# A change to a kernel

A Trainium2 kernel in Tile. Each change is traced through the code before it is run; then its result is given, and at the end why.

## The inputs

From the reference program:

~~~python
D_MODEL = 2048
BATCH = 1
SEQ = 256
DEPTH = 1
CONV_WIDTH = D_MODEL // 2
DW_CONV_SIZE = 31
SG_WIDTH = D_MODEL // 2
SG_CHUNK = 128
SG_GROUPS = 8
SG_GROUP_DIM = SG_WIDTH // SG_GROUPS
N_HEADS = D_MODEL // 128
N_KV_GROUPS = 4
HEADS_PER_GROUP = N_HEADS // N_KV_GROUPS
HEAD_DIM = D_MODEL // 32
CMP_BLOCK = 32
CMP_STRIDE = 16
CMP_HIDDEN = 4 * HEAD_DIM
SLC_BLOCK = 64
SLC_TOP_N = 16
WINDOW = 512
NSA_Q_BLOCK = 64
D_FF = 5632
FFN_CONV_SIZE = 3
A_IN = 2 * CONV_WIDTH
B_IN = 2 * SG_WIDTH
Q_IN = N_HEADS * HEAD_DIM
KV_IN = 6 * N_KV_GROUPS * HEAD_DIM
NSA_GATE_IN = 3 * N_HEADS
MERGE_IN = 3 * D_MODEL
N_IN = A_IN + B_IN + Q_IN + KV_IN + NSA_GATE_IN + MERGE_IN
EPS = 1e-6
NEG = -1e30
FORCE = 1e4
kernel_name = "hybrid_conformer_gmlp_nsa_block"
~~~

The reference program's inputs, by name, type and shape:

~~~text
x: float32 [1, 256, 2048]
norm_mix_pre: float32 [1, 2048]
norm_mix_post: float32 [1, 2048]
norm_ffn_pre: float32 [1, 2048]
norm_ffn_post: float32 [1, 2048]
w_in: float32 [1, 2048, 12848]
conv_a_w: float32 [1, 31, 1024]
conv_a_b: float32 [1, 1024]
ln_a_g: float32 [1, 1024]
ln_a_b: float32 [1, 1024]
w_a_out: float32 [1, 1024, 2048]
ln_b_g: float32 [1, 1024]
ln_b_b: float32 [1, 1024]
sg_w: float32 [1, 8, 128, 128]
sg_b: float32 [1, 8, 128]
w_b_out: float32 [1, 1024, 2048]
cmp_pe_k: float32 [1, 32, 64]
cmp_w1_k: float32 [1, 32, 64, 256]
cmp_w2_k: float32 [1, 256, 64]
cmp_pe_v: float32 [1, 32, 64]
cmp_w1_v: float32 [1, 32, 64, 256]
cmp_w2_v: float32 [1, 256, 64]
w_c_out: float32 [1, 1024, 2048]
w_o: float32 [1, 2048, 2048]
w_up: float32 [1, 2048, 11264]
ffn_conv_w: float32 [1, 3, 11264]
ffn_conv_b: float32 [1, 11264]
w_down: float32 [1, 5632, 2048]
~~~

## The kernel

This version passes the check below. Parts that the changes do not touch are left out, as marked.

~~~python
from collections import deque
from contextlib import ExitStack
import concourse.bass as bass
import concourse.tile as tile
from concourse import mybir
from concourse._compat import with_exitstack
F32 = mybir.dt.float32
R = mybir.dt.float32r
AF = mybir.ActivationFunctionType
ALU = mybir.AluOpType
AX = mybir.AxisListType
PSUM = bass.MemoryType.PSUM
D = 2048
T = 256
KT = 16
FF = 5632
NFT = FF // 128
EPS = 1e-6
EARLY = [(0, 1), (2, 3), (4, 5), (6, 7), (8, 9), (11, 12), (13, 14), (15, 16), (17, 18), (19, 20)]
PLAIN = [*range(22, 33), 10, 21, *range(33, NFT)]
MADE = [(0, 2), (0, 4), (0, 6), (0, 8), (1, 1), (1, 3), (1, 5), (1, 7)]
BA, BB, BC, BG = 2100, 2200, 2200, 2500
PR = 1000
NW0, _ = 9, 6
S1, S2, S3 = 6, 12, 14
TINY = 1e-30
NEG = -1e30
C_NMP, C_NFP, C_CW, C_CB, C_LG, C_LB, C_PK, C_PV, C_FW, C_FB = 0, 16, 32, 280, 288, 296, 304, 320, 336, 600
N_FP = 688
K_MK, K_CA, K_C1, K_BM, K_KM, K_RJ, K_ID, K_END = 0, 256, 288, 320, 448, 512, 516, 644
@with_exitstack
def block(ctx: ExitStack, tc: tile.TileContext, x, xf, fp, cst, rows, sgw, w1, w2, wf_a, wt_bv, wf_bu, wf_c,
          wt_vs, wf_q, wt_g, wt_p, wt_o, wf_up, wt_dn, wt_dq, out):
    nc = tc.nc
    V, S, PE, G = nc.vector, nc.scalar, nc.tensor, nc.gpsimd
    PZ = ctx.enter_context(tc.tile_pool(name="pz", bufs=1))
    P0 = ctx.enter_context(tc.tile_pool(name="p0", bufs=1))
    PS = ctx.enter_context(tc.tile_pool(name="ps", bufs=4, space=PSUM))
    marks = set()
    PB = {}
    def banks(single, double):
        if PB:
            PB["ctx"].close()
        PB["ctx"] = ctx.enter_context(ExitStack())
        PB["pool"] = PB["ctx"].enter_context(tc.tile_pool(name=f"pb{single}{len(marks)}", bufs=single, space=PSUM))
        PB["double"] = double
    def bank(shape, name):
        return PB["pool"].tile(shape, F32, tag="bg", name=name)
    def two_banks(shape, name):
        return PB["pool"].tile(shape, F32, tag="bg2", bufs=PB["double"], name=name)
    def row(i0, n):
        return bass.AP(tensor=rows.tensor, offset=rows.offset + i0, ap=[[0, 128], [1, n]])
    bg = deque()
    debt = [0.0]
    def pump(ns):
        debt[0] = min(debt[0], 0.0) + ns if not bg else debt[0] + ns
        while bg and debt[0] > 0:
            try:
                debt[0] -= next(bg[0])
            except StopIteration:
                bg.popleft()
    uid = [0]
    behind = []
    def fetch(src, n):
        uid[0] += 1
        raw = P0.tile([128, 1024], F32, tag="wraw", bufs=5, name=f"wraw{uid[0]}")
        fetched[0] = nc.sync.dma_start(raw[:, :n], src).ins
        return raw
    fetched = [None]
    def split2(raw):
        hi = P0.tile([128, 1024], R, tag="whi", bufs=4, name="s" + raw.name)
        lo = P0.tile([128, 1024], R, tag="wlo", bufs=4, name="r" + raw.name)
        for c in (slice(0, 512), slice(512, 1024)):
            with chained():
                a = S.activation(hi[:, c], raw[:, c], AF.Copy)
                v = V.tensor_sub(lo[:, c], raw[:, c], hi[:, c].bitcast(F32))
            chain[:] = [a.ins, v.ins]
        return hi, lo
    chain = []
    def chained():
        order = ExitStack()
        for ins in chain:
            order.enter_context(tc.issue_after(ins))
        return order
    def piece(src, n, into=None):
# ... lines 86 to 89 left out
        else:
            hi = P0.tile([128, 1024], R, tag="whi", bufs=4, name=f"whi{uid[0]}")
            lo = P0.tile([128, 1024], R, tag="wlo", bufs=4, name=f"wlo{uid[0]}")
# ... lines 93 to 101 left out
    def granule(src):
        return [piece(src[:, a:a + 1024], 1024) for a in (0, 1024)]
    def ftile(src, mov):
        hs = granule(src)
        ps = PS.tile([128, 2, T], F32, tag="acc", name=f"ps{uid[0]}")
        mm_f(ps, hs, mov)
        return ps
    def mm_f(ps, ws, mov):
        for run in lumps(ps, ws, mov):
            run()
    def lumps(ps, ws, mov, t=None):
        ts = slice(0, T) if t is None else slice(t * 128, t * 128 + 128)
        n = 8 * len(ws)
        m = 8 if n > 8 else 7
        def h(ks):
            for k in ks:
                c = (k % 8) * 128
                ins = PE.matmul(ps[:, :, ts], lhsT=ws[k // 8][0][:, c:c + 128], rhs=mov[:, k, :, ts],
                                start=(k == 0 and not t), stop=(k == n - 1), skip_group_check=t is not None).ins
            return ins
        def l(ks):
            for k in ks:
                c = (k % 8) * 128
                ins = PE.matmul(ps[:, 1, ts], lhsT=ws[k // 8][1][:, c:c + 128], rhs=mov[:, k, 0, ts], start=False,
                                stop=False, skip_group_check=True).ins
            return ins
        return [lambda: h(range(m)), lambda: l(range(n)), lambda: h(range(m, n))]
    pe_last = [None]
    def in_line(work, *args):
        with tc.issue_after(pe_last[0]):
            pe_last[0] = work(*args)
    def mm_t(ps, xh, xl, hi, lo, first, last):
        PE.matmul(ps, lhsT=xh, rhs=hi, start=first, stop=False)
        PE.matmul(ps, lhsT=xh, rhs=lo, start=False, stop=False)
        return PE.matmul(ps, lhsT=xl, rhs=hi, start=False, stop=last).ins
    def until(name):
        while name not in marks:
            try:
                debt[0] -= next(bg[0])
            except StopIteration:
                bg.popleft()
    def mark(name):
        marks.add(name)
        yield 0
    T1 = {}
    def fsum(ps, dst, scale=1.0, rb=None):
        t1 = T1["pool"].tile([128, T], F32, tag="q", bufs=T1["bufs"], name=f"t1_{uid[0]}")
        with tc.high_priority(offset=int(PR)):
            S.activation(t1, ps[:, 1], AF.Copy)
            V.tensor_add(t1 if rb is not None else dst, ps[:, 0], t1)
            if rb is not None:
                V.scalar_tensor_tensor(dst, t1, scale, rb, op0=ALU.mult, op1=ALU.mult)
    act_last = [None]
    def rsqrt(pool, var, n, nm):
        if n == T:
            y, t = q1("rsy" + nm), q1("rst" + nm)
        else:
            y = pool.tile([128, n], F32, tag=f"rs_y{n}", bufs=2, name="rsy" + nm)
            t = pool.tile([128, n], F32, tag=f"rs_t{n}", bufs=2, name="rst" + nm)
        act_last[0] = S.activation(y, var, AF.Sqrt).ins
        V.reciprocal(y, y)
        V.tensor_mul(t, y, y)
        V.scalar_tensor_tensor(t, t, -0.5, var, op0=ALU.mult, op1=ALU.mult)
        V.scalar_tensor_tensor(y, t, 1.5, y, op0=ALU.add, op1=ALU.mult)
        return y
    PZ.tile([128, 112], F32, name="fill")
    fps = PZ.tile([128, N_FP], F32, name="fps")
    idn = P0.tile([128, 128], F32, name="idn")
    P1c = ExitStack()
    P1 = P1c.enter_context(tc.tile_pool(name="p1", bufs=1))
    T1["pool"], T1["bufs"] = P1, 12
    def q1(name, shape=(128, T)):
        return P1.tile(list(shape), F32, tag="q", bufs=12, name=name)
    def s16(pool, shape, dt, name):
        return pool.tile(shape, dt, tag="s16", bufs=1 if pool is P0 else 3, name=name)
    def s8(shape, dt, name):
        return P1.tile(shape, dt, tag="s8", bufs=4, name=name)
    xt = s16(P1, [128, KT, T], F32, "xt")
    raws = []
    def xin(a, b, queue=nc.sync):
        with ExitStack() as after:
            if a >= 4:
                after.enter_context(tc.issue_after(fetched[0]))
            fetched[0] = queue.dma_start(xt[:, a:b], xf[:, a:b]).ins
    xin(0, 1, S)
    S.dma_start(fps[:, 0:C_CW], fp[:, 0:C_CW])
    xin(1, 2, S)
    raws.append(fetch(wt_bv[0, :, 0:512], 512))
    nc.sync.dma_start(raws[0][:, 512:], wt_bv[0, :, 512:])
    raws.append(fetch(wt_bv[1], 1024))
    for k in range(2, 5):
        if k % 2 == 0:
            xin(k, k + 2)
        raws.append(fetch(wt_bv[k], 1024))
    warm = PZ.tile([128, 1], F32, name="warm")
    G.memset(warm, 1.0)
# ... lines 198 to 200 left out
    wz = P1.tile([128, 512], mybir.dt.bfloat16, tag="q", bufs=12, name="wz")
    G.memset(wz, 1.0)
    wp0 = PS.tile([128, 512], F32, tag="acc", name="warm0")
    for i in range(int(NW0)):
        PE.matmul(wp0, lhsT=wz[:, 0:128], rhs=wz, start=True, stop=True)
    cs = P1.tile([128, K_END - 128], F32, name="cs")
    ones = P1.tile([128, 128], F32, name="ones")
    G.memset(ones, 1.0 / 1024)
    def diag(r, nm):
        dg = q1(f"dg{nm}", (128, 128)) if nm[0] == "h" else small(f"dg{nm}", (128, 128))
        return dg, V.tensor_scalar(dg, ident, r, None, op0=ALU.mult).ins
    def norm1(parts, nm, n=1):
        v = PZ.tile([128, n], F32, tag=f"ssv{n}", bufs=4, name="ssv" + nm)
        V.reduce_sum(v, parts, axis=AX.X)
        variance[0] = V.tensor_scalar(v, v, 1.0 / D, EPS, op0=ALU.mult, op1=ALU.add).ins
        return rsqrt(PZ, v, n, nm)
    variance = [None]
    junk = P0.tile([128, 512], mybir.dt.bfloat16, name="junk")
    hT = P0.tile([128, KT, 2, T], R, tag="hT", name="hT")
    def enter(k):
        w = fps[:, C_NMP + k:C_NMP + k + 1]
        with chained():
            a = S.activation(hT[:, k, 0], xt[:, k], AF.Copy, scale=w)
            v = V.scalar_tensor_tensor(hT[:, k, 1], xt[:, k], w, hT[:, k, 0].bitcast(F32), op0=ALU.mult,
                                       op1=ALU.subtract)
        chain[:] = [a.ins, v.ins]
    sq = s8([128, 4, T], F32, "sq")
    def square(k):
        i = k % 3 + 1 if k else 0
        with chained():
            a = S.activation(sq[:, i], xt[:, k], AF.Square)
            if k:
                v = V.tensor_add(sq[:, 0], sq[:, 0], sq[:, i])
                chain[:] = [a.ins, v.ins]
# ... lines 235 to 237 left out
    rh = PZ.tile([128, 2], F32, name="rh")
# ... lines 239 to 258 left out
    def rms_sum():
        ssp = bank([128, 2], "ssp")
        for t in range(2):
            in_line(lambda: PE.matmul(ssp[:, t:t + 1], lhsT=sq[:, 0, t * 128:t * 128 + 128], rhs=ones[:, 0:1],
                                      start=True, stop=True).ins)
        with tc.high_priority(offset=int(PR)):
            v = PZ.tile([128, 2], F32, tag="ssv2", bufs=4, name="ssvx")
            V.tensor_scalar(v, ssp, 1024.0 / D, EPS, op0=ALU.mult, op1=ALU.add)
            r0 = rsqrt(PZ, v, 2, "x")
            V.tensor_scalar(rh, r0, 0.5, None, op0=ALU.mult)
            return r0, [diag(r0[:, t:t + 1], f"h{t}")[0] for t in range(2)]
    def rms_all(dgs):
        rbp = bank([128, T], "rbp")
        for t in range(2):
            in_line(lambda: PE.matmul(rbp[:, t * 128:t * 128 + 128], lhsT=ones, rhs=dgs[t], start=True, stop=True).ins)
        with tc.high_priority(offset=int(PR)):
            S.activation(rb, rbp, AF.Copy, scale=1024.0)
    parts = []
    for k in range(2):
        enter(k)
        parts.append(split2(raws[k]))
    pv = {(cb, t): PS.tile([128, 512], F32, tag="acc", name=f"pv{cb}_{t}") for cb in range(2) for t in range(2)}
    tss = [slice(t * 128, t * 128 + 128) for t in range(2)]
    for k in range(KT):
# ... lines 283 to 302 left out
        if n < KT:
            if n >= 5:
                if n in (6, 8, 10):
                    xin(*{6: (6, 8), 8: (8, 12), 10: (12, 16)}[n])
                raws.append(fetch(wt_bv[n], 1024))
            enter(n)
            parts.append(split2(raws[n]))
            with tc.issue_after(fetched[0]):
                if n == 5:
# ... lines 312 to 320 left out
    def gelus(cb):
        for t in range(2):
            with tc.high_priority(offset=int(PR)):
                S.activation(vb[:, t, cb * 512:cb * 512 + 512], pv[cb, t], AF.Gelu, scale=r0[:, t:t + 1])
# ... lines 325 to 332 left out
    def lnb_gen():
        mv = P1.tile([128, 2, 2], F32, name="mv")
        st = P1.tile([128, 2, 2, 6], F32, name="bst")
# ... lines 336 to 340 left out
        var = P1.tile([128, 2], F32, name="bvar")
# ... lines 342 to 344 left out
        for t in range(2):
            V.tensor_scalar(vb[:, t], vb[:, t], mv[:, t, 0:1], r[:, t:t + 1], op0=ALU.subtract, op1=ALU.mult)
            yield 600
            for c in range(2):
# ... lines 349 to 353 left out
                yield 600
    bg.append(lnb_gen())
    bg.append(mark("vb"))
    G.memset(hb[:, :, 0:30], 0.0)
    At = s16(P1, [128, 8, 2, T], R, "At")
    def conv_gen(i):
        js = (2 * i, 2 * i + 1)
        def w(j, k):
            return fps[:, C_CW + j * 31 + k:C_CW + j * 31 + k + 1]
        for j in js:
            S.activation(ca[:, j], hb[:, j, 30:286], AF.Identity, bias=fps[:, C_CB + j:C_CB + j + 1],
                         scale=w(j, 30))
        for k in range(30):
            for j in js:
                V.scalar_tensor_tensor(ca[:, j], hb[:, j, k:k + T], w(j, k), ca[:, j], op0=ALU.mult,
                                       op1=ALU.add)
                yield 400
    def lna_gen():
        def total(acc, nm):
            ps = bank([128, T], "lnp" + nm)
            PE.matmul(ps, lhsT=ones, rhs=acc, start=True, stop=True)
            return ps
# ... lines 376 to 411 left out
    BUDGET = BA
    for j in range(8):
# ... lines 414 to 422 left out
        if j % 2:
            bg.append(conv_gen(j // 2))
        pump(BUDGET)
    bg.append(lna_gen())
    bg.append(mark("A"))
    BUDGET = BB
    ub = s8([128, 8, T], F32, "ub")
    Bt_box = {}
    def sg_gen(gi):
        ps = bank([128, 2, 128], f"psg{gi}")
        for t in range(2):
            PE.matmul(ps[:, t], lhsT=vb[:, t, gi * 128:gi * 128 + 128], rhs=rsg[:, 0, gi], start=True, stop=True)
        f = q1(f"sgf{gi}", (128, 2, 128))
        V.tensor_add(f, ps, rsg[:, 1, gi][:, None, :].to_broadcast([128, 2, 128]))
        u = ub[:, gi]
        V.tensor_mul(u, u, f.rearrange("p a t -> p (a t)"))
        yield 740
        Bt = Bt_box["t"]
        S.activation(Bt[:, gi, 0], u, AF.Copy)
        V.tensor_sub(Bt[:, gi, 1], u, Bt[:, gi, 0].bitcast(F32))
        yield 350
    Bt_box["t"] = s16(P1, [128, 8, 2, T], R, "Bt")
# ... lines 445 to 455 left out
    BUDGET = BC
# ... lines 457 to 461 left out
    kcb = P1.tile([128, 2, 32], F32, name="kcb")
    vbd = P1.tile([128, 2, 4, 128], F32, name="vbd")
# ... lines 464 to 470 left out
    def cmp_prep(kv):
# ... lines 472 to 474 left out
        for c in range(4):
            tmp = q1(f"bt{kv}{c}", (128, 4, 4, 16))
            G.memset(tmp[:, :, :, 15], 0.0)
            for i in range(4):
                jj = 4 * c + i
                V.tensor_scalar(tmp[:, i, :, 0:15], kd_t[:, kv, :, 2 * jj:2 * jj + 225:16], pe[:, jj:jj + 1], None,
                                op0=ALU.add)
                yield 150
            tf = tmp.rearrange("p i g n -> p i (g n)")
            S.activation(bk[:, 4 * c:4 * c + 4, 0], tf, AF.Copy)
            V.tensor_sub(bk[:, 4 * c:4 * c + 4, 1], tf, bk[:, 4 * c:4 * c + 4, 0].bitcast(F32))
            yield 350
    def cmp_gen(kv):
# ... lines 488 to 508 left out
        hid = P1.tile([128, 2, 64], F32, tag="hid", bufs=2, name=f"hid{kv}")
        for h in range(2):
            th = P1.tile([128, 64], F32, tag="hth", bufs=2, name=f"hth{kv}{h}")
# ... lines 512 to 536 left out
    sel = P1.tile([128, 64], F32, name="sel")
    with tc.issue_after(fetched[0]):
        V.tensor_add(sel, idn[:, 0:64], idn[:, 64:128])
    for kv in range(2):
        bg.append(cmp_prep(kv))
        bg.append(cmp_gen(kv))
    kkv = s8([128, 2, 1024], F32, "kkv")
    kk = kkv[:, 0].rearrange("p (g b t) -> p g b t", g=2, b=2)
# ... lines 545 to 549 left out
    gsg = P1.tile([128, 2, 48], F32, name="gsg")
    pvs = [[PS.tile([128, 304 if b == 0 else 256], F32, tag="acc", name=f"pvs{t}{b}") for b in range(2)]
           for t in range(2)]
    for b, (w, each, a0) in enumerate(((304, 3, 0), (256, 4, KT * 304))):
        for k0 in range(0, KT, each):
            ks = range(k0, min(k0 + each, KT))
            hi, lo = piece(wt_vs[:, a0 + k0 * w:a0 + (ks[-1] + 1) * w], len(ks) * w)
            for i, k in enumerate(ks):
                c = slice(i * w, i * w + w)
                for t in range(2):
                    ts = slice(t * 128, t * 128 + 128)
                    mm_t(pvs[t][b], hT[:, k, 0, ts], hT[:, k, 1, ts], hi[:, c], lo[:, c], k == 0, k == KT - 1)
            pump(BUDGET * len(ks) * w / 2240)
        for t in range(2):
            with tc.high_priority(offset=int(PR)):
# ... lines 565 to 568 left out
    V.tensor_scalar(gsgf, gsgf, 1.0, 0.5, op0=ALU.add, op1=ALU.mult)
# ... lines 570 to 575 left out
    def cmp_attn(qt):
# ... lines 577 to 583 left out
        m = P1.tile([128, 16], F32, tag="cm", name=f"cm{qt}")
        def bc(a):
            return a[:, None, :].to_broadcast([128, 16, 16])
        def bi(a):
            return a[:, :, None].to_broadcast([128, 16, 16])
        V.tensor_add(e, psf, bc(cs[:, K_CA + qt * 16:K_CA + qt * 16 + 16]))
        V.reduce_max(m, e, axis=AX.X)
# ... lines 591 to 595 left out
        V.reduce_sum(m, e, axis=AX.X)
        V.tensor_scalar(m, m, TINY, None, op0=ALU.max)
# ... lines 598 to 609 left out
    def in_turns(work):
        last = None
        for out, lhsT, rhs, start, stop in work:
            with ExitStack() as order:
                if last is not None:
                    order.enter_context(tc.issue_after(last))
                last = PE.matmul(out, lhsT=lhsT, rhs=rhs, start=start, stop=stop, skip_group_check=True).ins
    half = [slice(0, 64), slice(64, 128)]
    class Unit:
        def __init__(self, qt, gg, br):
            self.at = qt, gg, br
            self.nm = f"{qt}{gg}{br}"
        def scores(self):
# ... lines 623 to 629 left out
            m = self.m = P1.tile([128, 2, 8], F32, tag="am", bufs=2, name="am" + self.nm)
# ... lines 631 to 687 left out
    def attn():
        units = [Unit(qt, gg, br) for qt in range(2) for gg in range(2) for br in range(2)]
        yield from units[0].scores()
        for n, u in enumerate(units):
            if n + 1 < len(units):
                yield from units[n + 1].scores()
            yield from u.weights()
            if u.at[2] == 0:
                O = bank([128, 4, 128], "O" + u.nm)
            yield from u.values(O)
    for qt in range(2):
        bg.append(cmp_attn(qt))
    def alloc_C():
        Ct_box["t"] = s16(P1, [128, 8, 2, T], R, "Ct")
        Ct_box["ep"] = s16(P1, [128, 2, 2, 4, T], F32, "ep")
        banks(2, 1)
        yield 0
    def single():
        banks(4, 0)
        yield 0
    bg.append(alloc_C())
    bg.append(attn())
    bg.append(single())
    bg.append(mark("C"))
    BUDGET = BG
    mac = s16(P0, [128, 2, D], F32, "mac")
    mix = {}
    made = tc.dram_tile([len(MADE), 128, 2560], F32, name="made")
    def weight_sums():
        for n, (p, j) in enumerate(MADE):
            b, a, tt = (P1.tile([128, 1024], F32, tag=tag, name=f"{tag}{n}") for tag in ("sb", "sa", "st"))
            for x in (b, a):
                V.tensor_copy(x[:, 0:1], now[0][:, 0:1].bitcast(F32))
            G.dma_start(b, wt_dq[p, j][:, 0:1024])
            G.dma_start(a, wt_dq[p, j][:, 1024:])
            L, U = slice(0, 512), slice(512, 1024)
            yield
            V.tensor_sub(tt[:, L], b[:, L], a[:, U])
            yield
            V.tensor_sub(a[:, U], a[:, U], a[:, L])
            G.dma_start(made[n, :, 0:1024], a)
            yield
            V.tensor_sub(tt[:, U], b[:, L], a[:, U])
            G.dma_start(made[n, :, 1024:2048], tt)
            yield
            V.tensor_sub(b[:, U], b[:, U], tt[:, U])
            G.dma_start(made[n, :, 2048:], b[:, U])
            yield
            yield
    making, now = weight_sums(), [None]
    def branch(bi, act_of):
        for cb in range(4):
            pg = [PS.tile([128, 512], F32, tag="acc", name=f"pg{bi}{cb}{t}") for t in range(2)]
            for q in range(4):
                hs = granule(wt_g[(bi * 4 + cb) * 4 + q])
                for k in range(4 * q, 4 * q + 4):
                    hi, lo = hs[(k % 4) // 2]
                    c = slice((k % 2) * 512, (k % 2) * 512 + 512)
                    for t in range(2):
                        ts = slice(t * 128, t * 128 + 128)
                        mm_t(pg[t], hT[:, k, 0, ts], hT[:, k, 1, ts], hi[:, c], lo[:, c], k == 0, k == KT - 1)
                now[0] = hs[1][1]
                next(making, None)
                if q < 3:
                    pump(BUDGET)
            tgs = {}
            for t in range(2):
                for a in range(2):
                    tgs[t, a] = q1(f"mg{bi}{cb}{t}{a}")
                    with tc.high_priority(offset=int(PR)):
                        S.activation(tgs[t, a], pg[t][:, a * 256:a * 256 + 256], AF.Tanh, scale=rh[:, t:t + 1])
            marks.add("gates")
            pump(BUDGET)
            py = [PS.tile([128, 512], F32, tag="acc", name=f"py{bi}{cb}{t}") for t in range(2)]
            for q in range(2):
                hs = granule(wt_p[(bi * 4 + cb) * 2 + q])
                if cb == 0 and q == 0:
                    until("BAC"[bi])
                    if bi == 2:
                        mix["h"] = s16(P1, [128, KT, T], R, "mh")
                        mix["l"] = s16(P1, [128, KT, T], R, "ml")
                act = act_of()
                for k in range(4 * q, 4 * q + 4):
                    hi, lo = hs[(k % 4) // 2]
                    c = slice((k % 2) * 512, (k % 2) * 512 + 512)
                    for t in range(2):
                        ts = slice(t * 128, t * 128 + 128)
                        mm_t(py[t], act[:, k, 0, ts], act[:, k, 1, ts], hi[:, c], lo[:, c], k == 0, k == 7)
                now[0] = hs[1][1]
                next(making, None)
                if q == 0:
                    pump(BUDGET)
            for t in range(2):
                for a in range(2):
                    cc = slice(cb * 512 + a * 256, cb * 512 + a * 256 + 256)
                    y = mac[:, t, cc] if bi == 0 else tgs[t, a]
                    with tc.high_priority(offset=int(PR)):
                        V.scalar_tensor_tensor(y, tgs[t, a], 1.0, py[t][:, a * 256:a * 256 + 256], op0=ALU.add,
                                               op1=ALU.mult)
                        if bi:
                            V.tensor_add(mac[:, t, cc], mac[:, t, cc], y)
            if bi == 2:
                bg.append(mix_gen(cb))
            pump(BUDGET)
    def mix_gen(cb):
        for k in range(4 * cb, 4 * cb + 4):
            pt = bank([128, T], f"pm{k}")
            for t in range(2):
                PE.transpose(pt[:, t * 128:t * 128 + 128], mac[:, t, k * 128:k * 128 + 128], ident)
            S.activation(mix["h"][:, k], pt, AF.Copy, scale=0.5)
            V.scalar_tensor_tensor(mix["l"][:, k], pt, 0.5, mix["h"][:, k].bitcast(F32), op0=ALU.mult,
                                   op1=ALU.subtract)
            yield 500
    branch(0, lambda: Bt_box["t"])
    branch(1, lambda: At)
    until("A")
    branch(2, lambda: Ct_box["t"])
    mh, ml = mix["h"], mix["l"]
    x2 = s16(P1, [128, 2, D], F32, "x2")
    for t in range(2):
        G.dma_start(x2[:, t], x[t])
    rw = s8([128, D], F32, "rnmp")
    G.dma_start(rw, row(0, D))
    y1 = s16(P0, [128, 2, D], F32, "y1")
    ss1 = [PZ.tile([128, 4], F32, tag="ss4", bufs=3, name=f"ss1{t}") for t in range(2)]
    ss2 = PZ.tile([128, 2, 4], F32, tag="ss8", name="ss2")
    po = {}
    def wo(cb, p):
        return wt_o[cb * 4 + p // 2][:, (p % 2) * 1024:(p % 2) * 1024 + 1024]
    def mm_o(cb, t, p, hl, halves=(0, 1)):
        if p == 0 and 0 in halves:
            po[cb, t] = PS.tile([128, 512], F32, tag="acc", name=f"po{cb}_{t}")
        ts = slice(t * 128, t * 128 + 128)
        for i in halves:
            k = 2 * p + i
            last = mm_t(po[cb, t], mh[:, k, ts], ml[:, k, ts], hl[0][:, i * 512:i * 512 + 512],
                        hl[1][:, i * 512:i * 512 + 512], k == 0, k == KT - 1)
        return last
    def done_o(cb, t):
        cc = slice(cb * 512, cb * 512 + 512)
        S.activation(junk, po[cb, t], AF.Square, accum_out=ss1[t][:, cb:cb + 1])
        if cb < 3:
            V.tensor_mul(y1[:, t, cc], po[cb, t], rw[:, cc])
            return
        assert t == 0
        with tc.high_priority():
            r1 = norm1(ss1[t], f"o{t}")
            V.tensor_mul(y1[:, t, cc], po[cb, t], rw[:, cc])
            for c in range(4):
                cc = slice(c * 512, c * 512 + 512)
                V.scalar_tensor_tensor(y1[:, t, cc], y1[:, t, cc], r1, x2[:, t, cc], op0=ALU.mult, op1=ALU.add)
    seq = {}
    def fixed(eng, op, *args, **kw):
        with ExitStack() as order:
            order.enter_context(tc.high_priority())
            for ins in seq.get(eng, ()):
                order.enter_context(tc.issue_after(ins))
            seq[eng] = [op(*args, **kw).ins]
    def order_of(last):
        seq[V] = seq[S] = list(last)
    def enter2(t, k):
        pt = bank([128, 128], f"ptf{t}{k}")
        ts = slice(t * 128, t * 128 + 128)
        tr = PE.transpose(pt, y1[:, t, k * 128:k * 128 + 128], ident)
        w = fps[:, C_NFP + k:C_NFP + k + 1]
        if t == 0 and k < 14:
            order_of(order2)
        fixed(S, S.activation, h2[:, k, 0, ts], pt, AF.Copy, scale=w)
        fixed(V, V.scalar_tensor_tensor, h2[:, k, 1, ts], pt, w, h2[:, k, 0, ts].bitcast(F32), op0=ALU.mult,
              op1=ALU.subtract)
        order2[:] = seq[S] + seq[V]
        return tr.ins
    order2 = []
    HELD = [(2, 5), (2, 6), (2, 7)] + [(3, p) for p in range(8)]
# ... lines 862 to 872 left out
    h2k = P0.tile([128, 4, 2, 1024], R, tag="hT", name="h2k")
# ... lines 874 to 876 left out
    for (cb, p), dst in zip(HELD, into):
        held.append(piece(wo(cb, p), 1024, None if dst is None else [dst]))
        mm_o(cb, 0, p, held[-1])
        if p == 7:
# ... lines 881 to 883 left out
    for n, (cb, p) in enumerate(HELD):
        for i in range(2):
# ... lines 886 to 889 left out
            if (n, i) == (3, 1):
                h2 = P0.tile([128, KT, 2, T], R, tag="hT", name="h2T")
            k = 2 * n + i - 7
            if k == 14:
                order_of(order2)
                fixed(S, S.activation, junk, po[3, 1], AF.Square, accum_out=ss1[1][:, 3:4])
            for k in ([k] if 0 <= k < 14 else [14, 15] if k == 14 else []):
                in_line(enter2, 0, k)
                if k % 4 == 3:
                    up = wf_up[k // 8][:, k // 4 % 2 * 1024:k // 4 % 2 * 1024 + 1024]
                    if k < 15:
                        behind.append(tuple(order2))
                        ws2[k // 8].append(piece(up, 1024))
                    else:
                        raw = fetch(up, 1024)
        if p == 7 and cb == 2:
            done_o(cb, 1)
    pu2 = [PS.tile([128, 2, T], F32, tag="acc", name=f"pu{f}") for f in range(2)]
    def up_hi(f, ks, t):
        ts = slice(t * 128, t * 128 + 128)
        for k in ks:
            ins = PE.matmul(pu2[f][:, :, ts], lhsT=ws2[f][k // 8][0][:, k % 8 * 128:k % 8 * 128 + 128],
                            rhs=h2[:, k, :, ts], start=(k == 0 and t == 0), stop=(k == KT - 1 and t == 1),
                            skip_group_check=True).ins
        return ins
    def up_lo(f, ks):
        for k in ks:
            ins = PE.matmul(pu2[f][:, 1], lhsT=ws2[f][k // 8][1][:, k % 8 * 128:k % 8 * 128 + 128],
                            rhs=h2[:, k, 0], start=False, stop=False, skip_group_check=True).ins
        return ins
    def residual(c):
        cc = slice(c * 512, c * 512 + 512)
        fixed(V, V.scalar_tensor_tensor, y1[:, 1, cc], y1[:, 1, cc], r1, x2[:, 1, cc], op0=ALU.mult, op1=ALU.add)
    v1 = PZ.tile([128, 1], F32, tag="ssv1", bufs=4, name="ssvo1")
    r1 = PZ.tile([128, 1], F32, tag="rs_y1", bufs=2, name="rsyo1")
    t1 = PZ.tile([128, 1], F32, tag="rs_t1", bufs=2, name="rsto1")
    fixed(V, V.reduce_sum, v1, ss1[1], axis=AX.X)
    fixed(V, V.tensor_scalar, v1, v1, 1.0 / D, EPS, op0=ALU.mult, op1=ALU.add)
    fixed(S, S.activation, r1, v1, AF.Sqrt)
    hi, lo = (P0.tile([128, 1024], R, tag=tag, bufs=4, name=tag + "last") for tag in ("whi", "wlo"))
    fixed(S, S.activation, hi, raw, AF.Copy)
    ws2[1].append((hi, lo))
    fixed(V, V.reciprocal, r1, r1)
    fixed(V, V.tensor_mul, t1, r1, r1)
    fixed(V, V.scalar_tensor_tensor, t1, t1, -0.5, v1, op0=ALU.mult, op1=ALU.mult)
    fixed(V, V.scalar_tensor_tensor, r1, t1, 1.5, r1, op0=ALU.add, op1=ALU.mult)
    quarter = [range(4 * c, 4 * c + 4) for c in range(4)]
    in_line(up_hi, 0, range(KT), 0)
    in_line(up_hi, 1, range(12), 0)
    for c in range(4):
# ... lines 940 to 944 left out
        if c == 0:
            residual(2)
            fixed(V, V.tensor_mul, y1[:, 1, 1536:], po[3, 1], rw[:, 1536:])
            in_line(up_hi, 1, range(12, KT), 0)
        elif c == 1:
            residual(3)
            fixed(V, V.tensor_sub, lo, raw, hi.bitcast(F32))
        if c:
            for f in range(2):
# ... lines 954 to 959 left out
    P2 = ctx.enter_context(tc.tile_pool(name="p2", bufs=1))
    P2b_ctx = ExitStack()
    sums_of = [P2.tile([128, 2, 5, 3, 128], R, name="se")]
    gh = [P2.tile([128, 11, T], R, tag="gh", bufs=4, name=f"gh{i}") for i in range(4)]
    gl = [P2.tile([128, 11, T], R, tag="gl", bufs=4, name=f"gl{i}") for i in range(4)]
    P2b = P2b_ctx.enter_context(tc.tile_pool(name="p2b", bufs=1))
    T1["pool"], T1["bufs"] = P2b, 2
    rb2 = P2b.tile([128, T], F32, name="rb2")
    def small(name, shape=(128, T), dt=F32):
        return P2b.tile(list(shape), dt, tag="fa", bufs=5, name=name)
# ... lines 970 to 973 left out
    for i in range(2):
        hi, lo = (P0.tile([128, 1024], R, tag=tag, bufs=4, name=f"{tag}f2{i}") for tag in ("whi", "wlo"))
        fixed(S, S.activation, hi, raw[i], AF.Copy)
        fixed(V, V.tensor_sub, lo, raw[i], hi.bitcast(F32))
        hs.append((hi, lo))
    with ExitStack() as order:
        order.enter_context(tc.high_priority())
# ... lines 981 to 993 left out
    for t in range(2):
        G.dma_start(kept_y[:, t], y1[:, t])
    sums_of.append(s16(P0, [128, 2, 5, 3, 128], R, "se2"))
    def sums_at(j):
        return sums_of[j // 5][:, 0, j % 5], sums_of[j // 5][:, 1, j % 5]
    pu2.append(PS.tile([128, 2, T], F32, tag="acc", name="pu2"))
    for run in lumps(pu2[2], hs, h2):
# ... lines 1001 to 1008 left out
    def g2(k, ts):
        return gh[k // 11][:, k % 11, ts], gl[k // 11][:, k % 11, ts]
    def loose(eng, op, *args, **kw):
        return op(*args, **kw)
    def sums(st, a0, a1, k0, dst, do=loose):
        h, l = g2(k0, H2)
        do(V, V.tensor_add, st[:, 1], a0[:, H2], a1[:, H2])
        do(V, V.tensor_sub, st[:, 2], st[:, 1], a0[:, H1])
        do(V, V.tensor_sub, st[:, 3], a1[:, H1], st[:, 2])
        do(S, S.activation, dst[0], st[:, 1:4], AF.Copy)
        do(V, V.tensor_sub, st[:, 0], a0[:, H1], a0[:, H2])
        do(S, S.activation, h, st[:, 0], AF.Copy)
        do(V, V.tensor_sub, dst[1], st[:, 1:4], dst[0].bitcast(F32))
        do(V, V.tensor_sub, l, st[:, 0], h.bitcast(F32))
    for i in range(NFT):
        acc = []
        for v in range(2):
            f = 2 * i + v
            with tc.issue_after(pe_last[0]):
                pu = pu2[f] if f < 3 else ftile(wf_up[f], h2)
            s = P2b.tile([128, T], F32, tag="fs", bufs=2, name=f"fs{f}")
            fsum(pu, s, rb=rb2)
            a = small(f"fa{f}")
            w = [fps[:, C_FW + f * 3 + k:C_FW + f * 3 + k + 1] for k in range(3)]
            S.activation(a, s, AF.Identity, bias=fps[:, C_FB + f:C_FB + f + 1], scale=w[2])
            V.scalar_tensor_tensor(a[:, 1:T], s[:, 0:T - 1], w[1], a[:, 1:T], op0=ALU.mult, op1=ALU.add)
            V.scalar_tensor_tensor(a[:, 2:T], s[:, 0:T - 2], w[0], a[:, 2:T], op0=ALU.mult, op1=ALU.add)
            acc.append(a)
        S.activation(acc[0], acc[0], AF.Silu)
        V.tensor_mul(acc[0], acc[0], acc[1])
        ts = H1 if i in [k for k, _ in EARLY] else slice(0, T)
        h, l = g2(i, ts)
        S.activation(h, acc[0][:, ts], AF.Copy)
        V.tensor_sub(l, acc[0][:, ts], h.bitcast(F32))
        for j, (k0, k1) in enumerate(EARLY):
            if i == k0:
                first = acc[0]
            elif i == k1:
                st = P2b.tile([128, 4, 128], F32, tag="st", name=f"st{j}")
                sums(st, first, acc[0], k0, sums_at(j))
    P2b_ctx.close()
    P2c = ctx.enter_context(tc.tile_pool(name="p2c", bufs=1))
    fin = P0.tile([128, 7168], F32, tag="hT", name="fin")
    res = fin[:, 0:4096].rearrange("p (t n) -> p t n", t=2)
    gain = fin[:, 4096:5120]
    turn = [0]
    def scratch():
        turn[0] ^= 1
        return fin[:, 5120 + 1024 * turn[0]:6144 + 1024 * turn[0]]
    ss3 = PZ.tile([128, 2, 8], F32, name="ss3")
    G.memset(ss3, 0.0)
    nc.sync.dma_start(gain, row(2048, 1024))
    order_of(())
    def high(hi, x):
        fixed(S, S.activation, hi, x, AF.Copy)
    def rest(lo, x, hi):
        fixed(V, V.tensor_sub, lo, x, hi.bitcast(F32))
    def weights(src, into=None):
        raw = fetch(src, 1024)
        hi, lo = (into[:, 0], into[:, 1]) if into is not None else ring(raw.name)
        high(hi, raw)
        rest(lo, raw, hi)
        return hi, lo
    def ring(name):
        return [P0.tile([128, 1024], R, tag=tag, bufs=4, name=f"{tag}{name}") for tag in ("whi", "wlo")]
    class Pair:
        def __init__(self, p):
            self.p = p
            main = [PS.tile([128, 512], F32, tag="acc", name=f"pd{p}a{i}") for i in range(4)]
            side = [bank([128, 512], f"pd{p}b{i}") for i in range(4)]
            if not p:
                main, side = side, main
            self.c = [main[0:2], main[2:4]]
            self.p1, self.p5, self.p6, self.p7 = side
            self.begun, self.left = set(), {}
        def mm(self, bank, a, w, last=False):
            first = id(bank) not in self.begun
            self.begun.add(id(bank))
            for j, (x, y) in enumerate(((0, 0), (0, 1), (1, 0))):
                ins = PE.matmul(bank, lhsT=a[x], rhs=w[y], start=first and j == 0, stop=last and j == 2).ins
            return ins
        def plain(self, i):
            hi, lo = weights(wt_dn[self.p, i])
            for n in range(2):
                c = slice(n * 512, n * 512 + 512)
                for t in range(2):
                    in_line(self.mm, self.c[t][n], g2(PLAIN[i], (H1, H2)[t]), (hi[:, c], lo[:, c]),
                            self.p == 0 and i == len(PLAIN) - 1)
        def quad(self, j):
            k0, k1 = EARLY[j]
            last = j == len(EARLY) - 1
            if (self.p, j) in MADE:
                return self.made(j)
            b, a = (fetch(wt_dq[self.p, j][:, x:x + 1024], 1024) for x in (0, 1024))
            L, U = slice(0, 512), slice(512, 1024)
            nm = f"q{self.p}_{j}"
            tt = scratch()
            (hb, lb), (ha, la), (ht, lt) = (ring(nm + x) for x in "bat")
            h4, l4 = (P2c.tile([128, 512], R, tag=tag, name=f"{tag}{nm}") for tag in ("h4", "l4"))
            high(hb, b)
            fixed(V, V.tensor_sub, tt[:, L], b[:, L], a[:, U])
            fixed(V, V.tensor_sub, a[:, U], a[:, U], a[:, L])
            high(ha, a)
            rest(lb, b, hb)
            fixed(V, V.tensor_sub, tt[:, U], b[:, L], a[:, U])
            high(ht, tt)
            rest(la, a, ha)
            fixed(V, V.tensor_sub, b[:, U], b[:, U], tt[:, U])
            high(h4[:, L], b[:, U])
            rest(lt, tt, ht)
            rest(l4[:, L], b[:, U], h4[:, L])
            self.seven(j, (hb, lb), (ha, la), (ht, lt), (h4, l4))
        def made(self, j):
            m = made[MADE.index((self.p, j))]
            b, a, t = (weights(x) for x in (wt_dq[self.p, j][:, 0:1024], m[:, 0:1024], m[:, 1024:2048]))
            raw = fetch(m[:, 2048:], 512)
            h4, l4 = (P2c.tile([128, 512], R, tag=tag, name=f"{tag}m{self.p}_{j}") for tag in ("h4", "l4"))
            high(h4, raw[:, 0:512])
            rest(l4, raw[:, 0:512], h4)
            self.seven(j, b, a, t, (h4, l4))
        def seven(self, j, b, a, t, f):
            k0, k1 = EARLY[j]
            last = j == len(EARLY) - 1
            L, U = slice(0, 512), slice(512, 1024)
            sh, sl = sums_at(j)
            s1, s2, s4 = ((sh[:, i], sl[:, i]) for i in range(3))
            for bank_, act, (h, l), c in (
                    (self.c[0][1], s4, b, L), (self.c[0][0], g2(k1, H1), b, U),
                    (self.p1, g2(k0, H1), a, L), (self.p5, s1, a, U),
                    (self.p7, g2(k0, H2), t, L), (self.p6, s2, t, U),
                    (self.c[1][0], g2(k1, H2), f, L)):
                side = any(bank_ is x for x in (self.p1, self.p5, self.p6, self.p7))
                in_line(self.mm, bank_, act, (h[:, c], l[:, c]), last and side)
        def at(self, t, n):
            x = (2 * self.p + n) * 512
            return res[:, t, x:x + 512]
        def combine(self):
            fixed(S, S.activation, self.at(0, 0), self.p1, AF.Copy)
            fixed(V, V.tensor_add, self.at(1, 0), self.p6, self.at(0, 0))
            fixed(V, V.tensor_add, self.at(0, 1), self.p5, self.at(1, 0))
            fixed(V, V.tensor_add, self.at(1, 1), self.p7, self.at(0, 1))
            fixed(V, V.tensor_add, self.at(1, 0), self.p7, self.at(1, 0))
        def result(self, t, n, do):
            r, col = self.at(t, n), 2 * self.p + n
            do(V, V.tensor_add, r, self.c[t][n], r)
            do(S, S.activation, junk, r, AF.Square, accum_out=ss3[:, t, col:col + 1])
        def result2(self, t, n):
            r, col, ps = self.at(t, n), 2 * self.p + n, self.c[t][n]
            a, b = slice(0, 256), slice(256, 512)
            V.tensor_add(r[:, a], ps[:, a], r[:, a])
            S.activation(junk[:, a], r[:, a], AF.Square, accum_out=ss3[:, t, col:col + 1])
            V.tensor_add(r[:, b], ps[:, b], r[:, b])
            V.scalar_tensor_tensor(junk[:, b], r[:, b], 1.0, r[:, b], op0=ALU.mult, op1=ALU.mult,
                                   accum_out=ss3[:, t, col + 1:col + 2])
        def weigh(self, t, n, do=loose):
            do(V, V.tensor_mul, self.at(t, n), self.at(t, n), gain[:, n * 512:n * 512 + 512])
    NP, NQ, KEEP = len(PLAIN), len(EARLY), 6
    first, second = Pair(0), None
    i = 0
    for j in range(NQ):
        while i < 3 + (NP - 6) * j // (NQ - 1):
            first.plain(i)
            i += 1
        first.quad(j)
    for i in range(i, NP):
        first.plain(i)
    first.combine()
    second = Pair(1)
    kept = []
    i = 0
    for j in range(NQ):
        while i < 3 + (NP - KEEP - 3) * j // (NQ - 1):
            second.plain(i)
            if i == 2:
                for t in range(2):
                    for n in range(2):
                        first.result(t, n, fixed)
            elif 3 <= i < 7:
                first.weigh((i - 3) // 2, (i - 3) % 2, fixed)
            elif i == 9:
                nc.sync.dma_start(gain, row(3072, 1024))
            i += 1
        second.quad(j)
        if j == len(EARLY) - 1:
            yb = s16(P0, [128, 2, D], F32, "yb")
            for t in range(2):
                G.dma_start(yb[:, t], kept_y[:, t])
        for x in range(0 if j < NQ - 5 else 1 if j < NQ - 1 else KEEP - 4):
            k = NP - KEEP + len(kept)
            into = None
            if j < NQ - 1:
                kt = P2.tile([128, 11, T], R, tag=("gh", "gl")[j % 2], bufs=4, name=f"kept{k}")
                into = kt[:, 0:8].rearrange("p (a b) c -> p a (b c)", a=2)
            kept.append((PLAIN[k], weights(wt_dn[1, k], into)))
    assert i == NP - KEEP and len(kept) == KEEP
    second.combine()
    for t in range(2):
        for n in range(2):
            c = slice(n * 512, n * 512 + 512)
            for k, (hi, lo) in kept:
                in_line(second.mm, second.c[t][n], g2(k, (H1, H2)[t]), (hi[:, c], lo[:, c]), k == PLAIN[-1])
            if n:
                S.activation(warm, ss3[:, 0, 2:3], AF.Sqrt)
            if t and n:
                second.result2(t, n)
            else:
                second.result(t, n, loose)
            if not n:
                second.weigh(t, n)
        r3 = norm1(ss3[:, t], f"d{t}")
        with tc.issue_after(variance[0]):
            second.weigh(t, 1)
        for c in range(4):
            for x, w in ((c * 512, 512),) if c < 3 or t == 0 else ((1536, 256), (1792, 256)):
                cc = slice(x, x + w)
                V.scalar_tensor_tensor(res[:, t, cc], res[:, t, cc], r3, yb[:, t, cc], op0=ALU.mult, op1=ALU.add)
                nc.sync.dma_start(out[t, :, cc], res[:, t, cc])
def _layout(inp):
    import numpy as np
# ... lines 1228 to 1231 left out
    def feat(w, cols):
        k = w.shape[0] // 128
        w = w[:, cols].reshape(k, 128, -1, 128)
        return c(w.transpose(2, 1, 0, 3)).reshape(w.shape[2], 128, k * 128)
    def tok(w, cols):
        k = w.shape[0] // 512
        w = w[:, cols].reshape(k, 4, 128, -1, 512)
        return c(w.transpose(3, 0, 2, 1, 4)).reshape(w.shape[3] * k, 128, 2048)
    def pm(a, n):
        a = a.reshape(-1, n, 128)
        return a.transpose(2, 1, 0).reshape(128, -1)
    ar = np.arange
    a_cols = np.concatenate([np.concatenate([ar(128) + 128 * i, ar(128) + 1024 + 128 * i]) for i in range(8)])
    q_cols = np.concatenate([4096 + ar(64) + 64 * (4 * (2 * gg + r) + j)
                             for gg in range(2) for j in range(4) for r in range(2)])
    kv = 5120
    c_cols = np.concatenate([kv + ar(256), kv + 256 + ar(256), kv + 512 + ar(256), kv + 1024 + ar(256)])
    n_cols = 6656 + (ar(16)[None, :] * 3 + ar(3)[:, None]).reshape(-1)
    vs_cols = np.concatenate([kv + 768 + ar(256), n_cols, kv + 1280 + ar(256)])
    wt_vs = w_in[:, vs_cols].reshape(16, 128, 560).transpose(1, 0, 2)
    wt_vs = np.concatenate([wt_vs[:, :, 0:304].reshape(128, -1), wt_vs[:, :, 304:].reshape(128, -1)], axis=1)
    up_cols = np.concatenate([np.concatenate([ar(128) + 128 * i, FF + ar(128) + 128 * i]) for i in range(NFT)])
    c_rows = q_cols - 4096
    wt_p = np.concatenate([tok(w, slice(None)) for w in
                           (g["w_b_out"][0], g["w_a_out"][0], g["w_c_out"][0][c_rows])])
    m0 = 6704
    g_cols = np.concatenate([m0 + 2048 + ar(2048), m0 + ar(2048), m0 + 4096 + ar(2048)])
    def halves(a):
        a = a.reshape(16, 2, 64, *a.shape[2:])
        return c(a.swapaxes(0, 1).swapaxes(1, 2)).reshape(128, 16, *a.shape[3:])
    w1 = np.stack([halves(g["cmp_w1_k"][0]), halves(g["cmp_w1_v"][0])])
    w1 = w1.reshape(2, 128, 4096)
    w2 = np.stack([g["cmp_w2_k"][0], g["cmp_w2_v"][0]]).reshape(2, 2, 128, 64)
    w2 = w2.transpose(2, 0, 1, 3)
    w2 = np.concatenate([w2, w2], axis=3)
    def paired(a):
        return a[..., up_cols]
    fp = np.concatenate([
        pm(g["norm_mix_pre"][0], 16), pm(g["norm_ffn_pre"][0], 16), pm(g["conv_a_w"][0], 8),
        pm(g["conv_a_b"][0], 8), pm(g["ln_a_g"][0], 8), pm(g["ln_a_b"][0], 8),
        halves(g["cmp_pe_k"][0]), halves(g["cmp_pe_v"][0]),
        pm(paired(g["ffn_conv_w"][0]), 2 * NFT), pm(paired(g["ffn_conv_b"][0]), 2 * NFT)], axis=1)
    rows = np.concatenate([g["norm_mix_post"][0], g["norm_ffn_post"][0], g["ln_b_g"][0], g["ln_b_b"][0],
                           g["sg_b"][0].reshape(-1)])
    dn = g["w_down"][0].reshape(NFT, 128, 2, 2, 512).transpose(2, 0, 3, 1, 4)
    plain = c(dn[:, PLAIN].transpose(0, 1, 3, 2, 4)).reshape(2, len(PLAIN), 128, 1024)
    k0, k1 = [k for k, _ in EARLY], [k for _, k in EARLY]
    quads = np.concatenate([dn[:, k1, 1], dn[:, k1, 0], dn[:, k0, 0], dn[:, k0, 1]], axis=3)
    cst = np.zeros((128, K_END), f32)
    p = ar(128)
    cst[:, K_ID:K_ID + 128] = np.eye(128)
    cst[:, K_MK + 128:K_MK + 256] = np.where(p[None, :] <= p[:, None], 0.0, NEG)
    n = ar(16)
    for qt in range(2):
        ok = (16 * n[None, :] + 31 <= qt * 128 + p[:, None]) & (n[None, :] < 15)
        cst[:, K_CA + 16 * qt:K_CA + 16 * qt + 16] = np.where(ok, 0.0, NEG)
        cst[:, K_C1 + 16 * qt:K_C1 + 16 * qt + 16] = ok
    pj, pr = p // 32, (p // 16) % 2
    cst[:, K_BM:K_BM + 128] = np.where(pr[:, None] == (p // 64)[None, :], 0.5, 0.0)
    cst[:, K_RJ:K_RJ + 4] = pj[:, None] == ar(4)[None, :]
    cst[:, K_KM:K_KM + 64] = np.where((p // 64)[:, None] == ((ar(64) // 16) % 2)[None, :], 0.5, 0.0)
    return {
        "x": c(g["x"].reshape(2, 128, D)), "xf": c(g["x"].reshape(T, KT, 128).transpose(2, 1, 0)), "fp": c(fp), "cst": cst, "rows": c(rows),
        "sgw": c(g["sg_w"][0].transpose(2, 0, 1)), "w1": w1, "w2": w2,
        "wf_a": feat(w_in, a_cols), "wt_bv": c(w_in[:, 3072:4096].reshape(KT, 128, 1024)), "wf_bu": feat(w_in, slice(2048, 3072)),
        "wf_c": feat(w_in, c_cols), "wt_vs": wt_vs, "wf_q": feat(w_in, q_cols), "wt_g": tok(w_in, g_cols),
        "wt_p": wt_p, "wt_o": tok(g["w_o"][0], slice(None)), "wf_up": feat(g["w_up"][0], up_cols),
        "wt_dn": plain, "wt_dq": quads,
    }
def kernel(**inputs):
    import numpy as np
    import concourse.bacc as bacc
    from concourse.bass_utils import run_bass_kernel_spmd
    lay = _layout(inputs)
    nc = bacc.Bacc("TRN2", target_bir_lowering=False, num_devices=1, dynamic_dma_scratch_size=2048)
    arrays, args = {}, []
    for name, a in lay.items():
        arrays[f"in_{name}_dram"] = a
        args.append(nc.dram_tensor(f"in_{name}_dram", a.shape, mybir.dt.from_np(a.dtype), kind="ExternalInput").ap())
    args.append(nc.dram_tensor("out_0_dram", (2, 128, D), F32, kind="ExternalOutput").ap())
    with tile.TileContext(nc, schedule_with_timeline_sim=True) as tc:
        block(tc, *args)
# ... lines 1314 to 1316 left out
~~~

## The check

Each version is built for the chip and then run in the instruction-level simulator with its race detector on. The run must end, and the outputs must be finite and agree with the reference within bounds. A version can fail by a data race, a semaphore race, a deadlock, NaN or inf, wrong values, a read of memory that it has not written, or a refusal by the build. The simulator fills memory that was never written with NaN and refuses most reads of bytes that still belong to an earlier tile. Tile gives a tile its slot at its first write; tiles of one tag take their slots in the order in which the code first writes them, while other ready work may be reordered; a deadlock over slots is found when the kernel is built.

## Change 1, to the kernel above

~~~diff
--- before.py
+++ after.py
@@ -17,8 +17,9 @@
 NFT = FF // 128
 EPS = 1e-6
 EARLY = [(0, 1), (2, 3), (4, 5), (6, 7), (8, 9), (11, 12), (13, 14), (15, 16), (17, 18), (19, 20)]
-PLAIN = [*range(22, 33), 10, 21, *range(33, NFT)]
-MADE = [(0, 2), (0, 4), (0, 6), (0, 8), (1, 1), (1, 3), (1, 5), (1, 7)]
+LATE = [(22, 23), (24, 25), (26, 27)]
+PLAIN = [*range(28, 33), 10, 21, *range(33, NFT)]
+MADE = [(0, 2), (0, 4), (0, 6), (0, 8), (0, 10), (0, 11), (0, 12), (1, 1), (1, 3), (1, 5), (1, 7), (1, 9), (1, 10), (1, 11)]
 BA, BB, BC, BG = 2100, 2200, 2200, 2500
 PR = 1000
 NW0, _ = 9, 6
@@ -1048,6 +1049,8 @@
                 sums(st, first, acc[0], k0, sums_at(j))
     P2b_ctx.close()
     P2c = ctx.enter_context(tc.tile_pool(name="p2c", bufs=1))
+    sums_of.append(P2c.tile([128, 2, len(LATE), 3, 128], R, name="sl"))
+    PAIRS = EARLY + LATE
     fin = P0.tile([128, 7168], F32, tag="hT", name="fin")
     res = fin[:, 0:4096].rearrange("p (t n) -> p t n", t=2)
     gain = fin[:, 4096:5120]
@@ -1095,8 +1098,8 @@
                     in_line(self.mm, self.c[t][n], g2(PLAIN[i], (H1, H2)[t]), (hi[:, c], lo[:, c]),
                             self.p == 0 and i == len(PLAIN) - 1)
         def quad(self, j):
-            k0, k1 = EARLY[j]
-            last = j == len(EARLY) - 1
+            k0, k1 = PAIRS[j]
+            last = j == len(PAIRS) - 1
             if (self.p, j) in MADE:
                 return self.made(j)
             b, a = (fetch(wt_dq[self.p, j][:, x:x + 1024], 1024) for x in (0, 1024))
@@ -1127,8 +1130,8 @@
             rest(l4, raw[:, 0:512], h4)
             self.seven(j, b, a, t, (h4, l4))
         def seven(self, j, b, a, t, f):
-            k0, k1 = EARLY[j]
-            last = j == len(EARLY) - 1
+            k0, k1 = PAIRS[j]
+            last = j == len(PAIRS) - 1
             L, U = slice(0, 512), slice(512, 1024)
             sh, sl = sums_at(j)
             s1, s2, s4 = ((sh[:, i], sl[:, i]) for i in range(3))
@@ -1162,13 +1165,22 @@
                                    accum_out=ss3[:, t, col + 1:col + 2])
         def weigh(self, t, n, do=loose):
             do(V, V.tensor_mul, self.at(t, n), self.at(t, n), gain[:, n * 512:n * 512 + 512])
-    NP, NQ, KEEP = len(PLAIN), len(EARLY), 6
+    def late(j):
+        k0, k1 = LATE[j]
+        tmp = scratch()
+        a = tmp[:, 0:512].rearrange("p (k t) -> p k t", k=2)
+        gi, gk = divmod(k0, 11)
+        fixed(V, V.tensor_add, a, gh[gi][:, gk:gk + 2].bitcast(F32), gl[gi][:, gk:gk + 2].bitcast(F32))
+        sums(tmp[:, 512:].rearrange("p (s t) -> p s t", s=4), a[:, 0], a[:, 1], k0, sums_at(len(EARLY) + j), fixed)
+    NP, NQ, KEEP = len(PLAIN), len(PAIRS), 6
     first, second = Pair(0), None
     i = 0
     for j in range(NQ):
         while i < 3 + (NP - 6) * j // (NQ - 1):
             first.plain(i)
             i += 1
+        if 2 <= j < 2 + len(LATE):
+            late(j - 2)
         first.quad(j)
     for i in range(i, NP):
         first.plain(i)
@@ -1189,7 +1201,7 @@
                 nc.sync.dma_start(gain, row(3072, 1024))
             i += 1
         second.quad(j)
-        if j == len(EARLY) - 1:
+        if j == len(PAIRS) - 1:
             yb = s16(P0, [128, 2, D], F32, "yb")
             for t in range(2):
                 G.dma_start(yb[:, t], kept_y[:, t])
@@ -1275,7 +1287,7 @@
                            g["sg_b"][0].reshape(-1)])
     dn = g["w_down"][0].reshape(NFT, 128, 2, 2, 512).transpose(2, 0, 3, 1, 4)
     plain = c(dn[:, PLAIN].transpose(0, 1, 3, 2, 4)).reshape(2, len(PLAIN), 128, 1024)
-    k0, k1 = [k for k, _ in EARLY], [k for _, k in EARLY]
+    k0, k1 = [k for k, _ in EARLY + LATE], [k for _, k in EARLY + LATE]
     quads = np.concatenate([dn[:, k1, 1], dn[:, k1, 0], dn[:, k0, 0], dn[:, k0, 1]], axis=3)
     cst = np.zeros((128, K_END), f32)
     p = ar(128)
~~~

### Trace

1. The diff, hunk by hunk.
 - Constants: `LATE` has three pairs (22..27). `PLAIN` loses 22..27, so its length goes from 24 to 18. `MADE` goes from 8 to 14 entries, and `made` (a DRAM tile) becomes [14, 128, 2560].
 - After `P2b_ctx.close()`: new tile `sl` in P2c, [128, 2, 3, 3, 128], appended to `sums_of`; `PAIRS` has 13 entries.
 - `quad` and `seven`: take pairs and `last` from `PAIRS`.
 - `late(j)`: uses `scratch()`, reads and rewrites `gh`/`gl`, writes `sl`. `NQ` becomes 13.
 - First loop: `late(j - 2)` at j = 2, 3, 4. `yb` load keyed to j = 12.
 - `_layout`: `quads` built from `EARLY + LATE`.

2. Indices of the sums. `sums_of` is [se, se2, sl]: se2 is appended before the `NFT` loop, sl after it. `sums_at(10..12)` gives `sums_of[2]`, with `j % 5` = 0, 1, 2, inside the three slots. `late(0)`, `late(1)`, `late(2)` run at j = 2, 3, 4, while the first reads by `seven` are at j = 10, 11, 12. The writer precedes the reader under the same name.

3. Does `late` damage operands? `divmod(22, 11)` = (2, 0), then (2, 2) and (2, 4), so each pair lies inside `gh[2]`. The main loop uses `ts = H1 if i in [k for k, _ in EARLY] else slice(0, T)`, so both members of each late pair have full columns. `a` rebuilds the two tiles as hi + lo before `sums` rewrites `g2(k0, H2)` with `a0[:, H1] - a0[:, H2]`. That is the operand `seven` wants for p7. `g2(k0, H1)`, `g2(k1, H1)` and `g2(k1, H2)` stay as they were. 22..27 have left `PLAIN`, so no plain product reads the altered half. The values agree with the early pairs.

4. Scratch and operand legality. `scratch()` gives 1024 floats of `fin`; `a` takes 512 and the four-part `st` takes 4 × 128 = 512. Both are SBUF operands of V and S, starting at partition 0. The next quad takes the other half, and Tile orders later reuse through the accesses to `fin`. The R tiles are read through `bitcast(F32)` and written by S or V, as `rest` and `high` do. No PSUM operand is added.

5. Space in P2c, in bytes per partition. `sl` is 2·3·3·128·4 = 9216, and h4 and l4 are 2048 each: 13312, against a printed P2b of rb2 1024 + q 2048 + fa 5120 + fs 2048 + st 2048 = 12288. The peak can therefore rise by 1024, so a total is needed.
 - P0: idn 512, wraw 20480, whi 16384, wlo 16384, junk 1024, hT 32768, s16 16384: 103936.
 - P2: se 15360, gh 45056, gl 45056: 105472.
 - PZ: fill 448, fps 2752 and small tiles of 32-byte units, about 768: 3968.
 - Sum with P2c: 226688. With 224 KiB active and the 2048 of `dynamic_dma_scratch_size` taken off, 227328 remain. About 640 bytes are spare on printed tiles. Lines 970 to 973 and others are unseen, so this is near the limit but shows no overflow.

6. Loop counts. First pair: `3 + 12 * j // 12` = 3 + j. At j = 0 plains 0..2, at j = 2 up to plain 4, at j = 12 up to 14, then 15..17 after the loop; stop on the c banks falls at `i == len(PLAIN) - 1` = 17. Second pair: `3 + 9 * j // 12`: j = 0 gives 3, j = 8 gives 9, j = 12 gives 12, equal to `NP - KEEP`. The marks i = 2, 3..6 and 9 are all passed. `kept` gets one at j = 8, 9, 10, 11 and two at j = 12: six. Both halves of the assertion hold. The side banks stop at j = 12.

7. Do the kept tiles take `gh`/`gl` slots too early? At j = 8 the gh slot of `gh[0]` is taken; its readers are quads 0..4 and plain 10 (index 5), all issued. At j = 9 it is `gl[0]`. At j = 10 it is `gh[1]`; its readers are quads 5..9 and plain 21 (index 6), all before. At j = 11 it is `gl[1]`. Kept tiles 38..43 read `gh[3]`, and the late pairs read `gh[2]`, neither recycled. Every wait points to PE work earlier in the code, so no cycle closes.

8. Who writes `made`? The entries in order: index 4 = (0,10), 5 = (0,11), 6 = (0,12), 7 = (1,1), 8 = (1,3), 9 = (1,5), 10 = (1,7), 11 = (1,9), 12 = (1,10), 13 = (1,11). The only printed writer is `weight_sums`, a generator driven by `next(making, None)`.
 - Yields per entry: after the two loads; after `tt[:, L]`; after the store of `a`; after the store of `tt`; after the store of `b[:, U]`; one bare yield. Six, so entry n occupies calls 6n+1 to 6n+6.
 - Calls: in `branch`, four in the `wt_g` loop over q and two in the `wt_p` loop, per cb. That is 6 × 4 cb × 3 branches = 72.

9. First trip: cb 0 of branch 0 makes calls 1..6 and finishes entry 0. Middle: cb 3 of branch 1 makes calls 43..48 and finishes entry 7, the last one the old list needed. Last: cb 3 of branch 2 makes calls 67..72 and finishes entry 11. Entries 12 and 13 need calls 73..84. After `branch(2, ...)` no printed line advances `making`; lines 862 to 872, 874 to 876, 881 to 883 and 886 to 889 are left out and nothing is assumed of them.

10. Are entries 12 and 13 read? In the second pair, `quad(10)` tests `(self.p, j) in MADE` and enters `made`: `m = made[MADE.index((1, 10))]` is `made[12]`. Then `weights(x) for x in (..., m[:, 0:1024], m[:, 1024:2048])` fetches 1024 columns twice, and `fetch(m[:, 2048:], 512)` the remainder. `quad(11)` does the same with `made[13]`. No store reaches those rows of DRAM on the printed lines, so the loads bring never-written bytes, which `seven` would feed to the second pair's banks and thus to the output columns of pair 1.

11. Entries 4..6 and 7..11 close: their stores come in calls up to 72, and the fetches come after them in the code on the same DRAM tile, which Tile tracks. The `sb`/`sa`/`st` tiles keep their sizes, and the extra trips fall in branch 2 with P1 still open (`ml` is taken from it there).

12. `_layout`: `quads` has 13 pairs, and `wt_dq[p, j]` is indexed to 12; `wt_dn` follows the new `PLAIN`. Both agree with the loops.

13. Weighing. The space margin is possible trouble but fits on printed lines. The made entries 12 and 13 fail on every schedule: 72 generator steps against 84 needed, with reads at j = 10 and 11 of the second pair. The forecast is a read of DRAM never written; since such memory is filled with NaN, the symptom might instead be reported as NaN.

Verdict before the run: it reads memory that it has not written, or goes out of bounds (chance of passing: 7 in 100).

### Result

The version produced NaN or inf.

~~~text
NonfiniteError: made_3131 has 131072 nan elements, 100%
~~~

## Trying a fix

Steps 9 and 10 found it: entries 12 and 13 of `made` are never stored. `made_3131` matches that DRAM tile, and 131072 is 128 × 1024, one 1024-column fetch, all NaN. Without the bare second `yield`, 14 × 5 = 70 steps fit in 72 calls.

~~~diff
--- before.py
+++ after.py
@@ -735,5 +735,4 @@
             G.dma_start(made[n, :, 2048:], b[:, U])
             yield
-            yield
     making, now = weight_sums(), [None]
     def branch(bi, act_of):
~~~

Entry 13 takes calls 66 to 70, so every row of `made` is stored by the end of branch 2, before `P1` closes. No tile, size or list changes. The next entry now rewrites `sb` one call after its last store is issued, but Tile holds that write for the store. The remaining risk is a fault of `late` or of the 13-pair loops that the NaN hid; steps 2 to 7 show none. Chance of passing: 88 in 100.

The patched version passed the check.

The run confirms that with five yields per entry the kernel passes, all 14 entries of `made` included; the patched version was not run on a chip. The patch cures the fault and keeps the whole change. It gives up the one idle call between entries, and two of the 72 calls stay spare. Draining `making` after `branch(2, ...)` would also trace the missing steps.

## Why change 1 failed

The deciding rule is from the code and the check's NaN fill: a generator traces only as many steps as it is advanced, and a store that is never traced writes nothing. The old eight entries reached their last store at call 47 of the 72, which protected the same lines. On a chip the loads would bring whatever those DRAM rows held into the down projection, so the outputs could not be relied on (not run).

The trace in hindsight. The cause was reached, and step 13 allowed that the symptom could be reported as NaN, as it was. Steps 8 to 10 decided it, and they hold. The 84 of steps 9 and 13 counts the bare `yield` after the last store, which call 83 would already have reached; 72 calls fall short either way. One sentence of step 4 is false, without effect on the verdict: "The next quad takes the other half". Quads 2 and 4 of the first pair are in `MADE` and go to `made`, which calls no `scratch()`, so after `late(0)` the other half goes to `late(1)`, and quad 3 reuses the half of `late(0)`, ordered through `fin`.

Step 5 rested on left-out lines and on an estimate for the small PZ tiles ("about 768", which the printed ones add up to in 32-byte units); the failing version already got past the build, so the space doubt is settled. Step 9 rested on the printed lines only for callers of `making`, and the results bear it out. No second fault was named, and the patched version showed none.

To carry over. When a change lengthens a list consumed by a generator that is advanced a fixed number of times, count the `next` calls that it takes to reach the last store of each entry, and compare with the calls that are made before the first read of that entry. Yields after the last store of the last entry need no call.
